# A change to a kernel

A Trainium2 kernel in Tile for eight cores. Each change is traced through the code before it is run; then its result is given, and at the end why.

## The inputs

From the reference program:

~~~python
D_MODEL = 1024
BATCH = 1
SEQ = 1024
DEPTH = 1
N_META = 16
DN_HEAD_DIM = 128
DN_HEADS = D_MODEL // DN_HEAD_DIM
DN_KEY_DIM = DN_HEADS * DN_HEAD_DIM
DN_VAL_DIM = DN_HEADS * DN_HEAD_DIM
QKV_DIM = 2 * DN_KEY_DIM + DN_VAL_DIM
DN_CONV = 4
CHUNK = 64
LEAD_PAD = (-N_META) % CHUNK
POOL_GROUPS = 4
POOL_WINDOWS = (2, 4, 8, 16)
POOL_GROUP_DIM = D_MODEL // 8
POOL_WIDTH = POOL_GROUPS * POOL_GROUP_DIM
POOL_OUT_GROUP = D_MODEL // POOL_GROUPS
N_BRANCHES = 2
SPLIT_SIZES = (QKV_DIM, DN_VAL_DIM, DN_HEADS, DN_HEADS, POOL_WIDTH, N_BRANCHES * D_MODEL)
IN_DIM = QKV_DIM + DN_VAL_DIM + 2 * DN_HEADS + POOL_WIDTH + N_BRANCHES * D_MODEL
D_FF = 256 * ((8 * D_MODEL // 3 + 255) // 256)
FFN_CONV = 3
NORM_EPS = 1e-6
kernel_name = 'hybrid_gdn_pool_meta_block'
_drawn_inputs = setup_float32
def setup_float32(seed: int = 0) -> dict:
    key = jax.random.key(0)
    ks = jax.random.split(key, 16)
    f32 = jnp.float32
    def normal(k, shape, scale):
        return jax.random.normal(k, shape, f32) * scale
    x = normal(ks[0], (BATCH, SEQ, D_MODEL), 1.0)
    meta_tokens = normal(ks[1], (N_META, D_MODEL), 1.0)
    norm_mix = 1.0 + normal(ks[2], (DEPTH, D_MODEL), 0.02)
    w_in = normal(ks[3], (DEPTH, D_MODEL, IN_DIM), D_MODEL ** -0.5)
    conv_qkv = normal(ks[4], (DEPTH, DN_CONV, QKV_DIM), DN_CONV ** -0.5)
    a_log = jnp.log(jax.random.uniform(ks[5], (DEPTH, DN_HEADS), f32, 1.0, 16.0))
    dt = jnp.exp(jax.random.uniform(ks[6], (DEPTH, DN_HEADS), f32, math.log(1e-3), math.log(1e-1)))
    dt_bias = dt + jnp.log(-jnp.expm1(-dt))
    head_norm = 1.0 + normal(ks[7], (DEPTH, DN_HEAD_DIM), 0.02)
    w_pool = normal(ks[8], (DEPTH, POOL_GROUPS, POOL_GROUP_DIM, POOL_OUT_GROUP), POOL_GROUP_DIM ** -0.5)
    pool_scale = 1.0 + normal(ks[9], (DEPTH, D_MODEL), 0.02)
    w_out = normal(ks[10], (DEPTH, D_MODEL, D_MODEL), D_MODEL ** -0.5)
    norm_ffn = 1.0 + normal(ks[11], (DEPTH, D_MODEL), 0.02)
    w_up = normal(ks[12], (DEPTH, D_MODEL, 2 * D_FF), D_MODEL ** -0.5)
    conv_ffn = normal(ks[13], (DEPTH, FFN_CONV, 2 * D_FF), FFN_CONV ** -0.5)
    w_down = normal(ks[14], (DEPTH, D_FF, D_MODEL), D_FF ** -0.5)
    norm_final = 1.0 + normal(ks[15], (D_MODEL,), 0.02)
    return {'x': x, 'meta_tokens': meta_tokens, 'norm_mix': norm_mix, 'w_in': w_in,
            'conv_qkv': conv_qkv, 'a_log': a_log, 'dt_bias': dt_bias, 'head_norm': head_norm,
            'w_pool': w_pool, 'pool_scale': pool_scale, 'w_out': w_out, 'norm_ffn': norm_ffn,
            'w_up': w_up, 'conv_ffn': conv_ffn, 'w_down': w_down, 'norm_final': norm_final}
def setup_float32(seed=0):
    import zlib
    import numpy as np
    out = dict(_drawn_inputs(seed))
    spreads = {}
    factors = {'norm_mix': 3.842,
     'head_norm': 27.535,
     'pool_scale': 22.164,
     'norm_ffn': 15.14,
     'norm_final': 8.173}
    for name, (base, spread) in spreads.items():
        noise = np.random.default_rng([zlib.crc32(name.encode()), seed]).standard_normal(out[name].shape)
        drawn = base * np.exp(spread * noise) if base else spread * noise
        out[name] = __import__('jax').numpy.asarray(drawn.astype(out[name].dtype))
    for name, factor in factors.items():
        out[name] = (out[name] * factor).astype(out[name].dtype)
    return out
def setup_inputs():
    return {k: jnp.asarray(v).astype(jnp.bfloat16) for k, v in setup_float32(0).items()}
~~~

## The kernel

This version passes the check below. Parts that the changes do not touch are left out, as marked.

~~~python
import numpy as np
import ml_dtypes
from concourse import mybir
import concourse.bass as bass
from concourse.libnrt import PhysicalAddress, get_dma_mask_from_physical, logical_to_physical_core_id
BF = mybir.dt.bfloat16
EN = mybir.EngineType
F32 = mybir.dt.float32
U16 = mybir.dt.uint16
ACT = mybir.ActivationFunctionType
ALU = mybir.AluOpType
EPS = 1e-6
# ... lines 13 to 51 left out
def kernel(tc, ins, outs):
    nc = tc.nc
    out = outs[0]
    V, S, T, G = nc.vector, nc.scalar, nc.tensor, nc.gpsimd
    cb_np, triu_np, masks_np, bands_np = _consts()
    cb_d = nc.inline_tensor(cb_np, name="cbf")
# ... lines 58 to 61 left out
    with tc.sbuf_pool(name="cst", bufs=1) as C, tc.sbuf_pool(name="wts", bufs=1) as W, tc.tile_pool(name="dr", bufs=1, space=bass.MemoryType.DRAM) as DR:
        apool = tc.sbuf_pool(name="apool", bufs=1)
        A = apool.__enter__()
# ... lines 65 to 72 left out
        wq = A.tile([128, 8, 384], BF, name="wq")
        def load_x(c):
            nc.sync.dma_start(out=xs[c][:] if c < 4 else xs[c], in_=xv[128 * c:128 * (c + 1), :])
        cbf = C.tile([128, 256], BF, name="cbf")
# ... lines 77 to 80 left out
        wt = A.tile([128, 8, 512], BF, name="wt")
# ... lines 82 to 113 left out
        lm = A.tile([128, 7, 2, 128], U16, name="lm")
        nc.sync.dma_start(out=lm[:].rearrange("p a b c -> p (a b c)"), in_=masks_d[:, :])
        for i, off in enumerate((pid * 128 + 3072, pid * 128 + 4624, pid * 128 + 5648, (pid // 2) * 128 + 4112)):
            nc.sync.dma_start(out=wt[:, :, 128 * i:128 * (i + 1)], in_=win_v[:, :, bass.ds(off, 128)])
        hnb = A.tile([128, 128], BF, name="hnb")
# ... lines 119 to 121 left out
        wp = A.tile([128, 128], BF, name="wp")
        nc.sync.dma_start(out=wp[:], in_=ins["w_pool"][0, 0])
        psb = A.tile([128, 128], BF, name="psb")
# ... lines 125 to 151 left out
        gns = C.tile([128, 28], F32, name="gns")
# ... lines 153 to 155 left out
        xT = A.tile([128, 8, 8, 128], BF, name="xT")
        with tc.psum_pool(name="pb", bufs=3) as PB, tc.psum_pool(name="p1", bufs=1) as P1P, tc.psum_pool(name="p2", bufs=2) as P2P, \
                tc.psum_pool(name="pm", bufs=2) as PM, \
                tc.sbuf_pool(name="wk", bufs=1) as K, tc.sbuf_pool(name="wr", bufs=2) as KR, tc.sbuf_pool(name="sm", bufs=3) as M:
            def big(shape, dt=F32):
                return PB.tile(shape, dt, name="big", tag="big")
            def mm(shape, dt=F32):
                return PM.tile(shape, dt, name="mm", tag="mm")
# ... lines 164 to 180 left out
            def front_dg(c):
                n = 16 if c < 0 else 128
                dgs[c] = KR.tile([128, 128], BF, name="dg")
                V.tensor_scalar(dgs[c][0:n, 0:n], cbf[0:n, 0:n], rstds[c][0:n, :], None, ALU.mult)
            def front_tr(c):
                n, xt = toks(c)
                if c < 0:
                    pxs[c] = [mm([128, 4, n]) for h in range(2)]
                elif c in (0, 2):
                    pxs[c] = [big([128, 4, n]) for h in range(2)]
                else:
                    pxs[c] = [P2P.tile([128, 4, n], F32, name="px", tag="p2") for h in range(2)]
                for k in range(8):
                    T.matmul(pxs[c][k // 4][:, k % 4, :], xt[:, 128 * k:128 * (k + 1)], dgs[c][0:n, 0:n], start=True, stop=True)
            def front_ev(c, eng=(0, 1)):
                for h in range(2):
                    dst = xTm[:, 4 * h:4 * h + 4, 0:16] if c < 0 else xT[:, c, 4 * h:4 * h + 4, :]
                    if eng[h]:
                        S.copy(dst, pxs[c][h][:])
                    else:
                        V.tensor_copy(dst, pxs[c][h][:])
            def front(c):
                front_dg(c)
                front_tr(c)
                front_ev(c)
            GM, G0, G1 = ("m", 16, 1, 0, 8), ("a", 128, 4, 16, 0), ("b", 128, 4, 528, 4)
            qkb = {g[0]: K.tile([128, 3, g[1] * g[2]], BF, name="qkb" + g[0]) for g in (GM, G0, G1)}
            egb, D, DD, qd, kbv, NQ, qs, rk, vq, kbs, kbe, kds, WU, NG = ({} for _ in range(14))
            KQV = (1, 0, 2)
# ... lines 210 to 212 left out
            pps, pgcs, pDs, pcs, ths, sqs, pBs = ({} for _ in range(7))
            def proj_mm(g, i):
                nm, n, m, off, _ = g
# ... lines 216 to 220 left out
                c0 = (off - 16) // 128
# ... lines 222 to 224 left out
            def proj_ev(g, i):
                nm, n, m, off, _ = g
                src = pps[nm, i][:] if nm == "m" else pps[nm, i][:].rearrange("p c t -> p (c t)")
                dst = pre[:, i, 3 + off:3 + off + n * m]
                if i == 0:
                    V.tensor_copy(dst, src)
                else:
                    S.copy(dst, src)
            def proj(g, parts=KQV):
                for i in parts:
                    proj_mm(g, i)
                    proj_ev(g, i)
            def gates_mm(pab, lo, cs):
                for c in cs:
                    for k in range(8):
                        T.matmul(pab[:, c - lo, :], xTm[:, k, :] if c == 8 else xT[:, c, k, :], wab[:, k, :], start=(k == 0), stop=(k == 7))
            def gates_0(pab, lo, hi):
                v = {a: b[:, lo:hi] for a, b in f9.items()}
                V.tensor_scalar(v["x1"], pab[:, :, 0], ea[:, 1:2], None, ALU.add)
                S.activation(v["tb"], pab[:, :, 1], ACT.Tanh, scale=0.5)
                S.activation(v["ab"], v["x1"], ACT.Abs)
                S.activation(v["e"], v["ab"], ACT.Exp, scale=-1.0)
            def gates_1(lo, hi):
                v = {a: b[:, lo:hi] for a, b in f9.items()}
                G.tensor_scalar(v["hb"], v["tb"], 0.25, 0.25, ALU.mult, ALU.add)
                G.tensor_scalar(v["nb"], v["tb"], -0.5, -0.5, ALU.mult, ALU.add)
                V.tensor_scalar(v["y"], v["e"], -0.307, 1.0, ALU.mult, ALU.add)
                V.tensor_tensor(v["y"], v["y"], v["e"], ALU.mult)
                S.activation(v["E"], v["y"], ACT.Exp)
                V.tensor_scalar(v["w"], v["e"], 1.0, None, ALU.add)
                V.tensor_tensor(v["de"], v["w"], v["E"], ALU.add)
                V.reciprocal(v["de"], v["de"])
                V.tensor_tensor(v["nu"], v["w"], v["E"], ALU.subtract)
                V.tensor_tensor(v["nu"], v["nu"], v["de"], ALU.mult)
                V.scalar_tensor_tensor(v["nu"], v["nu"], 2.0, v["y"], ALU.mult, ALU.add)
                V.scalar_tensor_tensor(v["nu"], v["x1"], 0.0, v["nu"], ALU.max, ALU.add)
                V.tensor_tensor(v["g"], v["nu"], nea[:, lo:hi], ALU.mult)
            def gates_2(lo, hi):
                v = {a: b[:, lo:hi] for a, b in f9.items()}
                pgc = mm([128, 2, hi - lo])
                T.matmul(pgc[:, 0], triuf, v["g"], start=True, stop=True)
                T.matmul(pgc[:, 1], ones[:], v["g"], start=True, stop=True)
                V.tensor_copy(e27[:, 0:2, lo:hi], pgc[:])
                V.tensor_scalar(v["ng"], e27[:, 0, lo:hi], -1.0, None, ALU.mult)
            def gates_3(lo, hi):
                V.tensor_tensor(e27[:, 2, lo:hi], e27[:, 1, lo:hi], e27[:, 0, lo:hi], ALU.subtract)
                S.activation(x27[:, :, lo:hi], e27[:, :, lo:hi], ACT.Exp)
            def decay_mm(g):
                nm, n, m, off, gc = g
                p = pDs[nm] = big([128, m, n])
                for j in range(m):
                    T.matmul(p[:, j, :], f9["g"][0:n, gc + j:gc + j + 1].to_broadcast([n, 128]), triuf[0:n, 0:n], start=(j == 0), stop=True, skip_group_check=True)
                egb[nm] = K.tile([128, m, n], BF, name="egb" + nm, tag="egbm" if nm == "m" else "egb")
                S.activation(egb[nm][:], p[:], ACT.Exp)
            def decay_mask(g):
                nm, n, m, off, gc = g
                T.matmul(pDs[nm][0:n], cbf[0:n, 0:n], cbf[0:n, 128:128 + n].unsqueeze(1).to_broadcast([n, m, n]), start=False, stop=True, skip_group_check=True)
                D[nm] = K.tile([128, m, n], BF, name="D" + nm, tag="Dm" if nm == "m" else "D")
            def decay_D(g):
                nm, n, m, off, gc = g
                for j in range(m):
                    S.activation(D[nm][0:n, j, :], pDs[nm][0:n, j, :], ACT.Exp, bias=f9["ng"][0:n, gc + j:gc + j + 1])
            def decay_q(g):
                nm, n, m, off, gc = g
                qd[nm] = K.tile([128, m, n], BF, name="qd" + nm)
                G.tensor_tensor(qd[nm][:], qkb[nm][:, 1, :].rearrange("p (j t) -> p j t", t=n), egb[nm][:], ALU.mult)
            def decay(g):
                decay_mm(g)
                decay_mask(g)
                decay_q(g)
                decay_D(g)
            def conv_mm(g, s):
                nm, n, m, off, gc = g
                N, i = n * m, KQV[s]
                p = pcs[nm, s] = big([128, N])
                for j in range(4):
                    T.matmul(p[:], diag[:, 4 * i + j, :], pre[:, i, off + j:off + j + N], start=(j == 0), stop=(j == 3))
            def conv_th(g, s):
                nm, n, m, off, gc = g
                th = KR.tile([128, n * m], BF, name="th" + nm, tag="thm" if nm == "m" else "th")
                S.activation(th[:], pcs[nm, s][:], ACT.Tanh, scale=0.5)
                V.scalar_tensor_tensor(qkb[nm][:, s, :], th[:], 1.0, pcs[nm, s][:], ALU.add, ALU.mult)
            def conv_sq(g, s):
                nm, n, m, off, gc = g
                q = qkb[nm]
                sqs[nm, s] = KR.tile([128, n * m], BF, name="sq" + nm, tag="sqm" if nm == "m" else "sq")
                if s == 0:
                    rk[nm] = K.tile([128, m], F32, name="rk" + nm)
                    qs[nm] = K.tile([128, 2, m], F32, name="qs" + nm)
                    S.activation(sqs[nm, s][:], q[:, 0, :], ACT.Square)
                else:
                    G.tensor_tensor(sqs[nm, s][:], q[:, 1, :], q[:, 1, :], ALU.mult)
            def conv_ps(g, s):
                nm, n, m, off, gc = g
                ps = mm([128, m])
                for j in range(m):
                    T.matmul(ps[0:n, j:j + 1], sqs[nm, s][:, n * j:n * (j + 1)], onesb[:, 0:1], start=True, stop=True)
                V.tensor_scalar(qs[nm][0:n, s, :], ps[0:n], 4 * EPS, None, ALU.add)
                if s == 0:
                    G.tensor_tensor(rk[nm][0:n], qs[nm][0:n, 0, :], mhalf[0:n, 0:m], ALU.pow)
            def conv(g, s):
                conv_mm(g, s)
                conv_th(g, s)
                if s < 2:
                    conv_sq(g, s)
                    conv_ps(g, s)
            def kk_0(g):
                nm, n, m, off, gc = g
                kbs[nm] = K.tile([128, m], F32, name="kbs" + nm)
                G.tensor_tensor(kbs[nm][0:n], rk[nm][0:n], f9["nb"][0:n, gc:gc + m], ALU.mult)
                DD[nm] = K.tile([128, m, 2, n], BF, name="DD" + nm, tag="DDm" if nm == "m" else "DD")
                V.tensor_tensor(DD[nm][0:n, :, 1, :], D[nm][0:n], rk[nm][0:n].unsqueeze(2).to_broadcast([n, m, n]), ALU.mult)
                NQ[nm] = K.tile([128, m, 3, 128], BF, name="NQ" + nm)
            def kk_1(g):
                nm, n, m, off, gc = g
                pB = big([128, m, n])
                for j in range(m):
                    T.matmul(pB[0:n, j, :], kbs[nm][0:n, j:j + 1].to_broadcast([n, n]), identf[0:n, 0:n], start=(j == 0), stop=True, skip_group_check=True)
                V.tensor_tensor(DD[nm][0:n, :, 0, :], DD[nm][0:n, :, 1, :], pB[0:n], ALU.mult)
            def kk_2(g, j0):
                nm, n, m, off, gc = g
                q = qkb[nm]
                w = min(2, m)
                p = P2P.tile([128, w, 2, n], F32, name="p2", tag="p2")
                for j in range(w):
                    js = slice(n * (j0 + j), n * (j0 + j + 1))
                    T.matmul(p[0:n, j], q[:, 0, js], q[:, 0:2, js], start=True, stop=True)
                V.tensor_tensor(NQ[nm][0:n, j0:j0 + w, 0:2, 0:n], p[0:n], DD[nm][0:n, j0:j0 + w], ALU.mult)
            def kk(g):
                kk_0(g)
                kk_1(g)
                for j0 in range(0, g[2], 2):
                    kk_2(g, j0)
            def kv(g):
                nm, n, m, off, gc = g
                q = qkb[nm]
                kds[nm] = K.tile([128, m], F32, name="kds" + nm)
                G.tensor_tensor(kds[nm][0:n], rk[nm][0:n], x27[0:n, 2, gc:gc + m], ALU.mult)
                kbe[nm] = K.tile([128, m], F32, name="kbe" + nm)
                G.tensor_tensor(kbe[nm][0:n], kbs[nm][0:n], x27[0:n, 0, gc:gc + m], ALU.mult)
                vq[nm] = K.tile([128, m], F32, name="vq" + nm)
                G.tensor_scalar(vq[nm][0:n], qs[nm][0:n, 1, :], 128 * EPS, 0.0, ALU.mult, ALU.add)
                pk = big([128, m, 2, 128], BF)
                for i in range(2):
                    for j in range(m):
                        T.transpose(pk[0:n, j, i, :], q[:, 2 * i, n * j:n * (j + 1)], ident)
                kbv[nm] = K.tile([128, m, 2, 128], BF, name="kbv" + nm)
                V.tensor_tensor(kbv[nm][0:n, :, 0, :], pk[0:n, :, 0, :], kbe[nm][0:n].unsqueeze(2).to_broadcast([n, m, 128]), ALU.mult)
                for j in range(m):
                    S.mul(NQ[nm][0:n, j, 2, :], pk[0:n, j, 0, :], kds[nm][0:n, j:j + 1])
                    S.mul(kbv[nm][0:n, j, 1, :], pk[0:n, j, 1, :], f9["hb"][0:n, gc + j:gc + j + 1])
                WU[nm] = K.tile([128, m, 2, 128], BF, name="WU" + nm)
                NG[nm] = K.tile([128, m, 2, 128], BF, name="NG" + nm)
            TXs = {}
            p1t = P1P.tile([128, 2, 2, 128], F32, name="p1t")
            p1n = [0]
            def inv_init(g, j0, w):
                nm, n = g[0], g[1]
# ... lines 383 to 403 stand in the diff
                    if not last:
                        T.matmul(p2[0:n, j, 0, :], TX[0:n, j, 1, :], P1[0:n, j], start=True, stop=True)
                    T.matmul(p2[0:n, j, 1, :], P1[0:n, j], TX[0:n, j, 1, :], start=True, stop=True)
# ... lines 407 to 413 stand in the diff
                        V.tensor_copy(TX[hi, :, 0, lo], p2[hi, :, 0, lo])
# ... lines 415 to 430 stand in the diff
                    T.matmul(p[:, j, 0, :], ident, qd[nm][:, j0 + j, :], start=False, stop=True, skip_group_check=True)
                S.copy(NG[nm][:, j0:j0 + w], p[:])
            states = {}
            Sfs = {}
            def scan(c):
                g = GM if c < 0 else (G0 if c < 4 else G1)
                nm, n, m, off, gc = g
                j = 0 if c < 0 else c % 4
                pS = mm([128, 128])
                T.matmul(pS[:], NQ[nm][0:n, j, 2, :], WU[nm][0:n, j, 1, :], start=True, stop=(c < 0))
                Sb = K.tile([128, 128], BF, name=f"Sb{c + 1}")
                Sf = KR.tile([128, 128], F32, name="Sf")
                if c < 0:
                    V.tensor_copy(Sb[:], pS[:])
                    V.tensor_copy(Sf[:], pS[:])
                else:
                    T.matmul(pS[:], NG[nm][:, j, 1, :], states[c][:], start=False, stop=True)
                    gt = x27[:, 1, gc + j:gc + j + 1]
                    V.scalar_tensor_tensor(Sb[:], Sfs[c][:], gt, pS[:], ALU.mult, ALU.add)
                    if c < 6:
                        V.scalar_tensor_tensor(Sf[:], Sfs[c][:], gt, pS[:], ALU.mult, ALU.add)
                states[c + 1] = Sb
                Sfs[c + 1] = Sf
            gz, yb, pins = {}, {}, {}
            tts, pTs = {}, {}
            def tok_a(c):
                n = 16 if c < 0 else 128
# ... lines 458 to 463 stand in the diff
                zz = KR.tile([128, 128], BF, name="zz")
                V.scalar_tensor_tensor(zz[0:n, :], tt[0:n, 0:128], 1.0, p[0:n, 0:128], ALU.add, ALU.mult)
                pin = KR.tile([128, 128], BF, name="pin", bufs=4)
                S.copy(pin[0:n, :], p[0:n, 384:512])
                pins[c] = pin
                G.tensor_tensor(zz[0:n, :], zz[0:n, :], hnb[0:n, :], ALU.mult)
                gz[c] = K.tile([128, 128], BF, name=f"gz{c + 1}")
                G.tensor_tensor(gz[c][0:n, :], tt[0:n, 128:256], zz[0:n, :], ALU.mult)
                G.tensor_tensor(gz[c][0:n, :], gz[c][0:n, :], zz[0:n, :], ALU.add)
            def tok_b(c):
                n = 16 if c < 0 else 128
                pin = pins[c]
                pp = mm([128, 128])
                if c < 0:
                    T.matmul(pp[:, 0:n], pin[0:n, :], band[0:16, 384:400], start=True, stop=True)
                else:
                    T.matmul(pp[:], pin[:], band[:, 0:128], start=True, stop=False)
                    if c == 0:
                        T.matmul(pp[:], pins[-1][0:16, :], band[0:16, 256:384], start=False, stop=True)
                    else:
                        T.matmul(pp[:], pins[c - 1][:], band[:, 128:256], start=False, stop=True)
                pTs[c] = KR.tile([128, 128], BF, name="pT")
                S.copy(pTs[c][:, 0:n], pp[:, 0:n])
            def tok_c(c):
                n = 16 if c < 0 else 128
                py = mm([128, 128])
# ... lines 490 to 521 stand in the diff
                if h:
                    S.copy(snd[:, c0 + 1:c0 + 1 + h, 0:2], py[:, 0:h, n - 2:n])
            def gain(w):
                return gns[:, 0:8].unsqueeze(2).to_broadcast([128, 8, w])
            def dummy(x, n):
                p = big([128, 512])
                for i in range(n):
                    T.matmul(p[:], x[:, 0:128], x[:, 512:1024], start=True, stop=True)
            def diags(i):
                G.tensor_tensor(diag[:, 4 * i:4 * i + 4, :], ident.unsqueeze(1).to_broadcast([128, 4, 128]),
                                gns[:, 16 + i:28:3].unsqueeze(2).to_broadcast([128, 4, 128]), ALU.mult)
            ea = K.tile([128, 2], F32, name="ea")
            with tc.manual_schedule(engines={EN.PE, EN.DVE, EN.Activation, EN.Pool}):
                for c in (0, -1, 1, 2, 3):
# ... lines 536 to 539 left out
                front_dg(0)
                front_tr(0)
                front_dg(1)
                front_ev(0, (0, 0))
                dummy(xs[0], 2)
                front_tr(1)
                pg = mm([128, 28], BF)
                T.transpose(pg[:], gn[:], cbf[0:28, 0:28])
                front_dg(2)
                front_ev(1, (1, 1))
                dummy(xs[0], 2)
                front_tr(2)
                V.tensor_copy(gns[:], pg[:])
                front_dg(3)
                front_ev(2, (1, 1))
                front_dg(-1)
                dummy(xs[0], 1)
                front_tr(3)
                V.tensor_tensor(wq[:, :, 128:256], wq[:, :, 128:256], gain(128), ALU.mult)
                G.tensor_tensor(wab[:], wab[:], gain(2), ALU.mult)
                G.tensor_copy(ea[:, 1:2], adt[:, 1:2])
                diags(1)
                diags(0)
                front_tr(-1)
                front_ev(3)
                pab = mm([128, 4, 2])
                gates_mm(pab, 0, range(4))
                S.activation(ea[:, 0:1], adt[:, 0:1], ACT.Exp)
                front_ev(-1, (1, 1))
                proj_mm(G0, 1)
                gates_0(pab, 0, 4)
                V.tensor_tensor(wq[:, :, 0:128], wq[:, :, 0:128], gain(128), ALU.mult)
                G.tensor_scalar(ea[:, 0:1], ea[:, 0:1], -1.0, 0.0, ALU.mult, ALU.add)
                G.tensor_scalar(nea[:], trf[:, 128:137], ea[:, 0:1], 0.0, ALU.mult, ALU.add)
                gates_1(0, 4)
                G.tensor_tensor(wq[:, :, 256:384], wq[:, :, 256:384], gain(128), ALU.mult)
                proj_mm(GM, 1)
                proj_ev(G0, 1)
                proj_ev(GM, 1)
                front_sq(4)
                proj_mm(G0, 0)
                proj_mm(GM, 0)
                proj_ev(GM, 0)
                gates_2(0, 4)
                proj_ev(G0, 0)
# ... lines 585 to 588 left out
                front_dg(4)
                inv_init(G0, 0, 2)
                inv_init(G0, 2, 2)
                conv_mm(G0, 0)
                conv_th(G0, 0)
                front_tr(4)
                conv_mm(G0, 1)
                conv_sq(G0, 0)
                front_dg(5)
                front_ev(4, (0, 1))
                conv_ps(G0, 0)
                conv_th(G0, 1)
                decay_mm(G0)
                front_tr(5)
                decay_mask(G0)
                decay_D(G0)
                front_ev(5, (0, 0))
                kk_0(G0)
                conv_sq(G0, 1)
                kk_1(G0)
                decay_q(G0)
                kk_2(G0, 0)
                kk_2(G0, 2)
                proj_mm(G0, 2)
                front_sq(6)
                front_rs(6)
                front_sq(7)
                front_rs(7)
                proj_ev(G0, 2)
                inv_init(G1, 0, 2)
# ... lines 619 to 718 stand in the diff
                V.tensor_copy(cfs[:, j, :], pc[:])
        apool.__exit__(None, None, None)
        V.tensor_scalar(warm[:], snd[:, 7, 129:130], 0.0, 1.0, ALU.mult, ALU.add)
        S.activation(warm[:], warm[:], ACT.Sqrt)
        with tc.collective(replica_groups=GROUPS, shared_outs=[rcv[:]], sems=1) as cc:
            inc = cc.remote_dma_broadcast_einops(rcv[:], snd[:], remote_sem=cc.sems[0], rearrange="R p S f -> S p R f")
            cc.wait_inc(cc.sems[0], inc, acquire=[rcv[:]])
        with tc.psum_pool(name="ph", bufs=2) as PH, tc.psum_pool(name="pu", bufs=4) as PU, tc.psum_pool(name="pd", bufs=1) as PD, \
                tc.sbuf_pool(name="wb", bufs=1, reuse_waits="tile") as B, tc.sbuf_pool(name="wf", bufs=4, reuse_waits="tile") as F:
            wd = B.tile([128, NF, 1024], BF, name="wd")
            wd_v = ins["w_down"][0].rearrange("(k p) e -> p k e", p=128)
            for j in range(NRES, 11):
                wu.append(B.tile([128, 8, 2, 256], BF, name=f"wu{j}"))
            for j in range(11):
                G.tensor_copy(wd[0:1, 2 * j, 0:1], rcv[0:1, 0, 0:1])
                nc.sync.dma_start(out=wd[:, 2 * j:2 * j + 2, :], in_=wd_v[:, 2 * j:2 * j + 2, :])
                if 3 <= j < 3 + 11 - NRES:
                    jj = NRES + j - 3
                    G.tensor_copy(wu[jj][0:1, 0, :, 0:1], rcv[0:1, 0, 0:2].unsqueeze(2))
# ... lines 738 to 748 left out
            for t in range(8):
                ph = PH.tile([128, 130], F32, name="ph")
                T.matmul(ph[:, 2:130], xo[:, 128 * t:128 * (t + 1)], ident, start=True, stop=False, skip_group_check=True)
                T.matmul(ph[:, 0:2], xh[:, 128 * t:128 * (t + 1)], cbf[0:2, 0:2], start=False, stop=False, skip_group_check=True)
                for r in range(8):
                    T.matmul(ph[:], wo[:, r, 128 * t:128 * (t + 1)], rcv[:, r, :], start=False, stop=(r == 7), skip_group_check=True)
                S.copy(hT[:, t, :], ph[:])
                V.tensor_tensor(hq[:, t, :], hT[:, t, :], hT[:, t, :], ALU.mult)
                V.tensor_scalar(hg[:, t, :], hT[:, t, :], gns[:, 8 + t:9 + t], None, ALU.mult)
# ... lines 758 to 761 left out
            S.activation(rms[:], pss[:], ACT.Sqrt, scale=1.0 / 1024, bias=epsc[:])
            S.activation(warm[:], rms[:, 0:1], ACT.Silu)
            rsb = B.tile([128, 130], BF, name="rsb")
            with nc.allow_low_precision(reason="the scale multiplies bf16 activations"):
# ... lines 766 to 774 left out
            for f in range(NF):
                cv = []
                for h in range(2):
# ... lines 778 to 782 left out
                    S.mul(t0[:], pu[:, 0:128], cfs[:, 0, ft:ft + 1])
                    t1 = F.tile([128, 128], F32, name=f"t1{h}")
                    V.scalar_tensor_tensor(t1[:], pu[:, 1:129], cfs[:, 1, ft:ft + 1], t0[:], ALU.mult, ALU.add)
                    t2 = F.tile([128, 128], BF, name=f"t2{h}")
                    V.scalar_tensor_tensor(t2[:], pu[:, 2:130], cfs[:, 2, ft:ft + 1], t1[:], ALU.mult, ALU.add)
                    cv.append(t2)
                sg = F.tile([128, 128], BF, name="sg")
                S.activation(sg[:], cv[0][:], ACT.Silu)
# ... lines 791 to 797 left out
            for h in range(2):
                hs = slice(512 * h, 512 * (h + 1))
                ho = slice(512 * (1 - h), 512 * (2 - h))
                S.activation(junk[:, hs], pd[:, hs], ACT.Square, scale=1.0 / 32, accum_out=sf[:, h:h + 1])
                V.tensor_tensor(pdn[:, ho], pd[:, ho], nfin[:, ho], ALU.mult)
            G.tensor_scalar(sf[:, 2:3], sf[:, 0:1], sf[:, 1:2], EPS, ALU.add, ALU.add)
            G.tensor_tensor(sf[:, 3:4], sf[:, 2:3], mhalf[:, 0:1], ALU.pow)
            fin = [B.tile([128, 512], BF, name=f"fin{h}") for h in range(2)]
            V.tensor_scalar(fin[0][:], pdn[:, 0:512], sf[:, 3:4], None, ALU.mult)
            S.mul(fin[1][:], pdn[:, 512:1024], sf[:, 3:4])
            ga = [B.tile([128, 8, 512], BF, name=f"ga{h}") for h in range(2)]
            for h in range(2):
                G.tensor_copy(ga[h][0:1, 0, 0:1], uT[0:1, 7, 0:1])
                G.memset(ga[h][:], 0.0)
# ... lines 812 to 825 left out
~~~

## The check

Each version is built for the chip and then run in the instruction-level simulator with its race detector on. The run must end, and the outputs must be finite and agree with the reference within bounds. A version can fail by a data race, a semaphore race, a deadlock, NaN or inf, wrong values, a read of memory that it has not written, or a refusal by the build. The simulator fills memory that was never written with NaN and refuses most reads of bytes that still belong to an earlier tile. Tile gives a tile its slot at its first write; tiles of one tag take their slots in the order in which the code first writes them, while other ready work may be reordered; a deadlock over slots is found when the kernel is built.

## Change 1, to the kernel above

~~~diff
--- before.py
+++ after.py
@@ -383,21 +383,28 @@
                 TX = K.tile([128, w, 2, n], BF, name=f"TX{nm}{j0}")
                 TXs[nm, j0] = TX
                 G.tensor_copy(TX[0:n], cbf[0:n, 0:n].unsqueeze(1).unsqueeze(1).to_broadcast([n, w, 2, n]))
-            def inv_level(g, j0, w, l, L):
+            P1s = {}
+            def inv_1(g, j0, l):
                 nm, n = g[0], g[1]
+                w = min(2, g[2])
                 TX, nq = TXs[nm, j0], NQ[nm]
                 p1 = p1t[:, p1n[0] % 2, 0:w, 0:n]
                 p1n[0] += 1
                 for j in range(w):
                     T.matmul(p1[0:n, j], nq[0:n, j0 + j, 0, 0:n], cbf[0:n, 0:n] if l == 0 else TX[0:n, j, 0, :], start=True, stop=True)
-                def msk(i):
-                    return lm[0:n, l, i, 0:n].unsqueeze(1).to_broadcast([n, w, n])
                 if l == 0:
+                    def msk(i):
+                        return lm[0:n, l, i, 0:n].unsqueeze(1).to_broadcast([n, w, n])
                     V.copy_predicated(TX[0:n, :, 0, :], msk(0), p1[0:n])
                     V.copy_predicated(TX[0:n, :, 1, :], msk(1), nq[0:n, j0:j0 + w, 0, 0:n])
                     return
                 P1 = KR.tile([128, w, n], BF, name="P1" + nm, tag="P1m" if nm == "m" else "P1", bufs=3)
                 S.copy(P1[0:n], p1[0:n])
+                P1s[nm, j0] = P1
+            def inv_2(g, j0, l):
+                nm, n = g[0], g[1]
+                w, L = min(2, g[2]), 7 if n == 128 else 4
+                TX, P1 = TXs[nm, j0], P1s[nm, j0]
                 p2 = P2P.tile([128, w, 2, n], F32, name="p2", tag="p2")
                 last = l == L - 1
                 for j in range(w):
@@ -407,7 +414,7 @@
                 if last and n == 128:
                     S.copy(TX[0:64, :, 1, 64:128], p2[0:64, :, 1, 64:128])
                 elif last:
-                    V.copy_predicated(TX[0:n, :, 1, :], msk(1), p2[0:n, :, 1, :])
+                    V.copy_predicated(TX[0:n, :, 1, :], lm[0:n, l, 1, 0:n].unsqueeze(1).to_broadcast([n, w, n]), p2[0:n, :, 1, :])
                 elif l == 5:
                     for b in (0, 64):
                         lo, hi = slice(b, b + 32), slice(b + 32, b + 64)
@@ -415,16 +422,16 @@
                         S.copy(TX[lo, :, 1, hi], p2[lo, :, 1, hi])
                 else:
                     V.copy_predicated(TX[0:n], lm[0:n, l, :, 0:n].unsqueeze(1).to_broadcast([n, w, 2, n]), p2[0:n])
-            def wung(g, j0, w):
-                nm, n, m, off, gc = g
+            def wung_w(g, j0):
+                nm, n, w = g[0], g[1], min(2, g[2])
                 TX = TXs[nm, j0]
-                p = P2P.tile([128, w, 2, 128], F32, name="p2", tag="p2")
+                p = big([128, w, 2, 128])
                 for j in range(w):
                     T.matmul(p[0:n, j], TX[0:n, j, 1, :], kbv[nm][0:n, j0 + j], start=True, stop=True)
                 S.copy(WU[nm][0:n, j0:j0 + w], p[0:n])
-                if nm == "m":
-                    return
-                p = P2P.tile([128, w, 2, 128], F32, name="p2", tag="p2")
+            def wung_n(g, j0):
+                nm, n, w = g[0], g[1], 2
+                p = big([128, w, 2, 128])
                 for j in range(w):
                     wj = WU[nm][0:n, j0 + j, 0, :]
                     T.matmul(p[:, j], wj, NQ[nm][0:n, j0 + j, 1:3, :], start=True, stop=False, skip_group_check=True)
@@ -458,6 +465,8 @@
                 p = big([128, 512])
                 for k in range(8):
                     T.matmul(p[0:n, :], xTm[:, k, 0:16] if c < 0 else xT[:, c, k, :], wt[:, k, :], start=(k == 0), stop=(k == 7))
+                    if k < 7:
+                        yield
                 tt = KR.tile([128, 384], BF, name="tt", bufs=3)
                 tts[c] = tt
                 S.activation(tt[0:n, :], p[0:n, 0:384], ACT.Tanh, scale=0.5)
@@ -490,32 +499,36 @@
                 T.matmul(py[0:n, :], pTs[c][:, 0:n], wp[:], start=True, stop=True)
                 yb[c] = K.tile([128, 128], BF, name=f"yb{c + 1}")
                 V.scalar_tensor_tensor(yb[c][0:n, :], tts[c][0:n, 256:384], 1.0, py[0:n, :], ALU.add, ALU.mult)
-            def outp(cs):
+            OP = {}
+            def outp_o(cs):
                 g = GM if cs[0] < 0 else (G0 if cs[0] < 4 else G1)
                 nm, n, m, off, gc = g
-                j0 = max(cs[0], 0) % 4
                 w = len(cs)
                 po = big([128, w, 128])
                 so = M.tile([128, w], F32, name="so", tag=f"so{w}")
-                for i, c in enumerate(cs):
-                    j = j0 + i
-                    T.matmul(po[0:n, i, :], NQ[nm][0:n, j, 1, 0:n], WU[nm][0:n, j, 1, :], start=True, stop=(c < 0))
+                for j, c in enumerate(cs):
+                    T.matmul(po[0:n, j, :], NQ[nm][0:n, j, 1, 0:n], WU[nm][0:n, j, 1, :], start=True, stop=(c < 0))
                     if c >= 0:
-                        T.matmul(po[0:n, i, :], NG[nm][:, j, 0, :], states[c][:], start=False, stop=True)
+                        T.matmul(po[0:n, j, :], NG[nm][:, j, 0, :], states[c][:], start=False, stop=True)
                     osq = KR.tile([128, 128], BF, name="osq")
-                    S.activation(osq[0:n, :], po[0:n, i, :], ACT.Square, scale=128 ** -0.5, accum_out=so[0:n, i:i + 1])
+                    S.activation(osq[0:n, :], po[0:n, j, :], ACT.Square, scale=128 ** -0.5, accum_out=so[0:n, j:j + 1])
                 vo = M.tile([128, w], F32, name="vo", tag=f"vo{w}")
-                G.tensor_tensor(vo[0:n, :], so[0:n, :], vq[nm][0:n, j0:j0 + w], ALU.add)
+                G.tensor_tensor(vo[0:n, :], so[0:n, :], vq[nm][0:n, 0:w], ALU.add)
                 ro = M.tile([128, w], F32, name="ro", tag=f"ro{w}")
                 G.tensor_tensor(ro[0:n, :], vo[0:n, :], mhalf[0:n, 0:w], ALU.pow)
-                ya = K.tile([128, w, 128], BF, name="ya", tag=f"ya{w}", bufs=1 + (w == 1))
-                for i, c in enumerate(cs):
-                    V.scalar_tensor_tensor(ya[0:n, i, :], po[0:n, i, :], ro[0:n, i:i + 1], gz[c][0:n, :], ALU.mult, ALU.mult)
-                py = big([128, w, 128])
+                ya = K.tile([128, w, 128], BF, name="ya", tag=f"ya{w}")
+                for j, c in enumerate(cs):
+                    OP[c] = (po[0:n, j, :], ro[0:n, j:j + 1], ya[0:n, j, :])
+            def outp_y(cs):
+                for c in cs:
+                    n = 16 if c < 0 else 128
+                    V.scalar_tensor_tensor(OP[c][2], OP[c][0], OP[c][1], gz[c][0:n, :], ALU.mult, ALU.mult)
+            def outp_t(cs):
+                n, w, c0 = (16 if cs[0] < 0 else 128), len(cs), cs[0]
+                py = P2P.tile([128, w, 128], F32, name="py", tag="p2")
                 for i, c in enumerate(cs):
                     T.matmul(py[:, i, 0:n], yb[c][0:n, :], cbf[0:n, 0:n], start=True, stop=False)
-                    T.matmul(py[:, i, 0:n], ya[0:n, i, :], cbf[0:n, 0:n], start=False, stop=True)
-                c0 = cs[0]
+                    T.matmul(py[:, i, 0:n], OP[c][2], cbf[0:n, 0:n], start=False, stop=True)
                 if c0 >= 0:
                     S.copy(snd[:, c0:c0 + w, 2:130], py[:])
                 h = w if c0 + w < 8 else w - 1
@@ -619,100 +632,196 @@
                 inv_init(G1, 2, 2)
                 inv_init(GM, 0, 1)
             gates_3(0, 4)
-            conv_ps(G0, 1)
-            proj(GM, (2,))
-            conv(G0, 2)
-            front(6)
-            front(7)
-            pab = mm([128, 5, 2])
-            gates_mm(pab, 4, range(4, 9))
-            def inv(g, l):
-                if g[0] == "m":
-                    inv_level(g, 0, 1, l, 4)
-                else:
-                    inv_level(g, 0, 2, l, 7)
-                    inv_level(g, 2, 2, l, 7)
-            def tok_step(i):
+            def each(fn, *args):
+                fn(*args)
+                yield
+            def second():
+                conv_ps(G0, 1)
+                proj(GM, (2,))
+                yield
+                pab = mm([128, 5, 2])
+                for c in (6, 7):
+                    front_dg(c)
+                    front_tr(c)
+                    yield
+                    if c == 6:
+                        conv_mm(G0, 2)
+                        yield
+                        yield
+                        yield
+                        conv_th(G0, 2)
+                    front_ev(c, (0, 1))
+                for c in (4, 5, 6, 7, 8):
+                    gates_mm(pab, 4, (c,))
+                    if c == 6:
+                        yield
+                yield
+                gates_0(pab, 4, 9)
+                gates_1(4, 9)
+                yield from proj_it(1)
+                yield from proj_it(0)
+                gates_2(4, 9)
+                gates_3(4, 9)
+                for s in range(3):
+                    conv_mm(GM, s)
+                    conv_th(GM, s)
+                yield
+                yield from conv_it(0)
+                conv_sq(G1, 0)
+                decay_mm(G1)
+                yield
+                yield
+                yield
+                yield from conv_it(1)
+                conv_ps(G1, 0)
+                yield
+                yield from proj_it(2)
+                decay_mask(G1)
+                decay_D(G1)
+                yield
+                kk_0(G1)
+                conv_sq(G1, 1)
+                kk_1(G1)
+                yield
+                yield
+                yield
+                decay_q(G1)
+                yield from conv_it(2)
+                kk_2(G1, 0)
+                yield
+                kk_2(G1, 2)
+                yield
+                for s in range(2):
+                    conv_sq(GM, s)
+                    conv_ps(GM, s)
+                conv_ps(G1, 1)
+                yield
+                decay(GM)
+                yield
+                kk(GM)
+            def proj_it(i):
+                c0 = 4
+                p = pps["b", i] = big([128, 4, 128])
+                for k in range(8):
+                    T.matmul(p[:], wq[:, k, 128 * i:128 * (i + 1)], xT[:, c0:c0 + 4, k, :], start=(k == 0), stop=(k == 7))
+                    yield
+                proj_ev(G1, i)
+            def conv_it(s):
+                conv_mm(G1, s)
+                yield
+                yield
+                yield
+                yield
+                conv_th(G1, s)
+            def tok_it(i):
                 if i <= 7:
-                    tok_a(i)
+                    yield from tok_a(i)
+                    yield
                 if -1 <= i - 1 <= 7:
                     tok_b(i - 1)
+                    yield
                 if -1 <= i - 2:
                     tok_c(i - 2)
-            inv(G0, 0)
-            proj(G1, (1,))
-            gates_0(pab, 4, 9)
-            gates_1(4, 9)
-            gates_2(4, 9)
-            gates_3(4, 9)
-            inv(G0, 1)
-            proj(G1, (0,))
-            conv(G1, 0)
-            inv(G0, 2)
-            proj(G1, (2,))
-            gnw = K.tile([128, 8], F32, name="gnw")
-            V.tensor_copy(gnw[0:1, 0:1], NQ["a"][0:1, 3, 1, 0:1])
-            V.tensor_copy(gnw[:], gns[:, 0:8])
-            for k in range(8):
-                V.tensor_scalar(wt[:, k, :], wt[:, k, :], gnw[:, k:k + 1], None, ALU.mult)
-            conv(G1, 1)
-            for i in range(3):
-                conv(GM, i)
-            inv(G0, 3)
-            decay(G1)
-            conv(G1, 2)
-            kk(G1)
-            inv(G0, 4)
-            decay(GM)
-            kk(GM)
-            inv(G1, 0)
-            G.tensor_scalar(hnb[:], hnb[:], 0.25, 0.0, ALU.mult, ALU.add)
-            G.tensor_tensor(wp[:], wp[:], psb[:], ALU.mult)
-            G.tensor_scalar(wp[:], wp[:], 0.5, 0.0, ALU.mult, ALU.add)
-            tok_step(-1)
-            inv(GM, 0)
-            kv(G0)
-            inv(G0, 5)
-            inv(G1, 1)
-            inv(GM, 1)
-            kv(GM)
-            tok_step(0)
-            inv(G0, 6)
-            inv(G1, 2)
-            inv(GM, 2)
-            wung(G0, 0, 2)
-            kv(G1)
-            inv(G1, 3)
-            inv(GM, 3)
-            wung(GM, 0, 1)
-            wung(G0, 2, 2)
-            tok_step(1)
-            scan(-1)
-            inv(G1, 4)
-            scan(0)
-            tok_step(2)
-            scan(1)
-            inv(G1, 5)
-            scan(2)
-            tok_step(3)
-            scan(3)
-            inv(G1, 6)
-            outp([-1])
-            wung(G1, 0, 2)
-            tok_step(4)
-            scan(4)
-            wung(G1, 2, 2)
-            tok_step(5)
-            scan(5)
-            outp([0, 1, 2, 3])
-            tok_step(6)
-            scan(6)
-            tok_step(7)
-            outp([4, 5])
-            tok_step(8)
-            tok_step(9)
-            outp([6])
-            outp([7])
+            def rest():
+                yield from each(kv, G0)
+                yield
+                yield
+                yield
+                yield from each(kv, GM)
+                yield from tok_it(-1)
+                yield from each(kv, G1)
+                yield
+                yield
+                yield
+                yield from tok_it(0)
+                wung_w(G0, 0)
+                yield
+                wung_w(G0, 2)
+                yield
+                yield from tok_it(1)
+                wung_n(G0, 0)
+                yield
+                wung_n(G0, 2)
+                yield
+                for i in range(2, 10):
+                    yield from tok_it(i)
+            def meta():
+                inv_1(GM, 0, 0)
+                yield
+                for l in range(1, 4):
+                    inv_1(GM, 0, l)
+                    yield
+                    inv_2(GM, 0, l)
+                    yield
+                wung_w(GM, 0)
+                yield
+                for c in range(-1, 4):
+                    scan(c)
+                    yield
+            with tc.manual_schedule(engines={EN.PE}):
+                bulk = second()
+                def fill(k):
+                    for _ in range(k):
+                        next(bulk, None)
+                def pair(fn, g, *a):
+                    fn(g, 0, *a)
+                    fn(g, 2, *a)
+                gnw = K.tile([128, 8], F32, name="gnw")
+                for l in range(7):
+                    pair(inv_1, G0, l)
+                    if l == 2:
+                        G.tensor_copy(gnw[0:1, 0:1], TXs["a", 2][0:1, 1, 1, 0:1])
+                        G.tensor_copy(gnw[:], gns[:, 0:8])
+                        for k in range(8):
+                            G.tensor_scalar(wt[:, k, :], wt[:, k, :], gnw[:, k:k + 1], 0.0, ALU.mult, ALU.add)
+                        G.tensor_scalar(hnb[:], hnb[:], 0.25, 0.0, ALU.mult, ALU.add)
+                        G.tensor_tensor(wp[:], wp[:], psb[:], ALU.mult)
+                        G.tensor_scalar(wp[:], wp[:], 0.5, 0.0, ALU.mult, ALU.add)
+                    if l > 0:
+                        fill(3)
+                        pair(inv_2, G0, l)
+                    fill(5)
+                for _ in bulk:
+                    pass
+                bulk = rest()
+                chain = meta()
+                for l in range(7):
+                    pair(inv_1, G1, l)
+                    next(chain, None)
+                    if l > 0:
+                        fill(3)
+                        pair(inv_2, G1, l)
+                        next(chain, None)
+                    fill(5)
+                pair(wung_w, G1)
+                next(chain, None)
+                fill(4)
+                pair(wung_n, G1)
+                for _ in chain:
+                    fill(4)
+                fill(2)
+                outp_o([-1])
+                scan(4)
+                outp_y([-1])
+                fill(4)
+                scan(5)
+                outp_o([0, 1, 2, 3])
+                fill(4)
+                scan(6)
+                outp_t([-1])
+                fill(6)
+                outp_y([0, 1, 2, 3])
+                outp_o([4, 5, 6, 7])
+                fill(6)
+                outp_t([0, 1, 2, 3])
+                for _ in bulk:
+                    pass
+                outp_y([4, 5])
+                outp_t([4, 5])
+                outp_y([6])
+                outp_t([6])
+                outp_y([7])
+                outp_t([7])
             for j in range(3):
                 pc = mm([128, 44], BF)
                 T.transpose(pc[:], cf[:, j, :], cbf[0:44, 0:44])
~~~

### Trace

**Step 1. Hunks in order.**
- `inv_level` splits into `inv_1` (writes a half of `p1t`, then TX at level 0, otherwise tile P1) and `inv_2` (tag "p2", writes TX). The new dict `P1s` carries P1 between them.
- The last-level mask of `inv_2` is spelled out from `lm`.
- `wung` splits into `wung_w` (writes WU) and `wung_n` (writes NG). Both move from tag "p2" to "big".
- `tok_a` becomes a generator that yields after matmuls k = 0..6.
- `outp` splits into `outp_o`, `outp_y` and `outp_t`. The `py` tile moves from "big" to "p2", and views are kept in `OP`.
- The straight program after `gates_3(0, 4)` becomes generators `second`, `rest` and `meta`, interleaved by `fill` and `next(chain)` under `manual_schedule(engines={EN.PE})`. The scaling of `wt`, with `gnw`, moves to GpSimd.

**Step 2. inv_1 and inv_2.** Does each `P1s[nm, j0]` hold the right level? Each pair runs `inv_1` for j0 = 0 and 2, then `inv_2` for both, within one l. P1 has `bufs=3` and two are alive, so a slot is free. "P1m" is a separate tag. The two `p1t` halves share one bank, but it is one tile, and Tile serialises same-bank accesses of two engines within a tensor. The explicit mask `lm[0:n, l, 1, 0:n]` equals the old `msk(1)`. L is 7 for n = 128 and 4 for n = 16, as the old calls passed. This closes.

**Step 3. First loop against `second()`.** Do the two "p2" slots lock? At l = 0, `fill(5)` ends on the third bare yield after `conv_mm(G0, 2)`, with both px tiles of `front_tr(6)` unread. At l = 1, `fill(3)` first runs `conv_th`, `front_ev(6, ...)` and `front_tr(7)`, then `front_ev(7)` and gates for 4, 5, 6, then gates 7, 8. Only then comes `inv_2`, which takes p2. Every reader is emitted before the next claim.

Then `proj_it(1)` spends its 8 yields as 5 + 3, and `proj_it(0)` likewise. The next fill(5) covers `gates_2`, `gates_3`, the GM convolutions and `conv_it(0)` up to its last yield. At l = 4, `decay_mm(G1)` takes a big slot that stays until `decay_D(G1)` at l = 6. In between, `conv_it(1)` and `proj_it(2)` each hold one, so at most two of three slots are held together. `kk_1` follows `decay_D`. The remainder is drained by `for _ in bulk: pass`. No slot cycle shows here.

**Step 4. gnw, wt, hnb, wp.** Are operands legal and written? `TXs["a", 2]` has shape [128, 2, 2, 128], so `[0:1, 1, 1, 0:1]` is inside it and was written by `inv_init(G0, 2, 2)`. `gnw` is then overwritten whole from `gns`. All operands are SBUF, so GpSimd's prohibition on PSUM does not apply. The scaling is emitted at l = 2 of the first loop, while `tok_a` and `tok_c` run only from `rest()`. Closed by `bulk = rest()` standing after that loop.

**Step 5. Chain calls in the second loop.** `meta()` gives, by call number: 1 = inv_1 level 0; 2 to 7 = levels 1 to 3, two each; 8 = `wung_w(GM, 0)`; 9 = scan(-1); 10 = scan(0); 11 = scan(1); 12, 13 = scan(2), scan(3).

The loop makes one call at l = 0 and two at each later l. So l = 1 makes 2, 3; l = 2 makes 4, 5; l = 3 makes 6, 7; l = 4 makes 8, 9. At l = 5 the first call, right after `pair(inv_1, G1, l)` and before that level's `fill(3)`, is number 10: scan(0). Fills done before it are 5 + 4 × (3 + 5) = 37.

**Step 6. What has `rest()` emitted after 37 resumptions?**
- kv(G0): yield 1; three bare yields: 2 to 4.
- kv(GM): 5.
- tok_it(-1): seven yields in tok_a, 6 to 12, one after it, 13. The tests `-1 <= i - 1` and `-1 <= i - 2` are false for i = -1.
- kv(G1): 14; bare yields 15 to 17.
- tok_it(0): 18 to 24, 25, then tok_b(-1) with 26. tok_c is skipped since i - 2 = -2.
- wung_w(G0, 0): 27. wung_w(G0, 2): 28.
- tok_it(1): 29 to 35, 36, then tok_b(0) with 37.
- Resumption 38 would run tok_c(-1) and `wung_n(G0, 0)`; 39 runs `wung_n(G0, 2)`.

So the generator is parked at yield 37, just before `wung_n(G0, 0)`.

**Step 7. Does scan(0) need what `wung_n(G0, 0)` writes?** For c = 0, g = G0, nm = "a", j = 0. It reads `NQ["a"][.., 0, 2, :]` (written by kv(G0)) and `WU["a"][.., 0, 1, :]` (yield 27). Since c >= 0 it also emits `T.matmul(pS[:], NG[nm][:, j, 1, :], states[c][:], start=False, stop=True)`. The only printed writer of NG is `S.copy(NG[nm][:, j0:j0 + w], p[:])` in `wung_n`. kv only creates the tile: `NG[nm] = K.tile(...)`. Hence the Python name exists and nothing raises a KeyError, but no byte of NG["a"] has been written when the read is emitted.

Could scheduling rescue it? No. Dependencies come from program order, so the later copy is a write after this read, and PE order is fixed by `manual_schedule`. The `wung_n` matmuls stand behind scan(0) on PE as well. The tile has no earlier write from which it would even have a slot. The old code had `wung(G0, 0, 2)`, which wrote NG too, before `scan(0)`.

**Step 8. Is the count robust?** Could `fill` act on an old `bulk`? `fill` reads the enclosing name, and `bulk = rest()` rebinds it, so all 37 count against `rest()`. The `second()` leftovers were drained first. In tok_a, `if k < 7: yield` gives seven yields, and `tok_it` adds one. The total 4 + 1 + 8 + 4 + 9 + 2 + 9 = 37 holds. scan(1) is call 11, after `fill(3)` has passed 38 and 39, so only scan(0) is early.

**Step 9. Remaining places.** In the tail, `outp_o([0, 1, 2, 3])` holds one big slot until `outp_y`. `outp_o([4, 5, 6, 7])` comes after that and holds one while tok_a uses the others. Its `states[7]` comes from scan(6), emitted earlier. The views in `OP` are set before `outp_y` uses them. `vq[..][0:n, 0:w]` matches w = 4 and w = 1. The `py` tile on "p2" holds at most [128, 4, 128] F32, one bank. No second fault appears there.

**Step 10. Weighing.** One fault is certain on every schedule: scan(0) multiplies by NG["a"] one resumption before its first write. Expected first sign is a read of a tile never written. If the builder instead turned the missing slot into a wait cycle it would be a deadlock, and if the read ran it would bring NaN. The forecast is the unwritten read.

Verdict before the run: it reads memory that it has not written, or goes out of bounds (chance of passing: 4 in 100).

### Result

The version read memory that it had not written, or went out of bounds.

~~~text
concourse.bass_interp.WorkerFailure: Worker process crashed during simulation: 1 (exit code 1), 2 (exit code 1), 3 (exit code 1), 4 (exit code 1), 5 (exit code 1), 6 (exit code 1), 7 (exit code 1), 8 (exit code 1)
Worker 1 raised RuntimeError: Attempt to read data for sbuf tensor NGa_1085 (id: 167) accessed memory that's uninitialized
(The other workers' errors are in this exception's `raised`, and on stderr.)
~~~

## Trying a fix

Steps 5 to 7 already found this fault. The message's tensor NGa_1085 is the tile `NG["a"]`: call 10 of `meta()` emits `scan(0)` after 37 resumptions of `rest()`, and `wung_n(G0, 0)` is in resumption 38. Workers 1 to 8 all stop on it. The repair must put that writer first.

~~~diff
--- before.py
+++ after.py
@@ -756,4 +756,5 @@
                 wung_w(GM, 0)
                 yield
+                yield
                 for c in range(-1, 4):
                     scan(c)
~~~

The extra yield makes `scan(0)` call 11, after 40 resumptions, so `wung_n(G0, 0)` (38) and `wung_n(G0, 2)` (39) precede every scan that reads them. `scan(3)` becomes call 14, after `pair(wung_w, G1)` and still before `scan(4)`; no `fill` count changes. Later counts give `gz[3]` at 56 against 73 and `yb[3]` at 76 against 79. The risk is a second fault that the early stop hid, such as a slot deadlock or race in the tail. Chance of passing: 85 in 100.

The patched version passed the check.

The run confirms that one added yield in `meta()` suffices; the patched version was not run on a chip. This cures the fault: `wung_n(G0, 0)` now really precedes `scan(0)`, with no line of the change undone. It gives up a little of the early start of the state chain: `scan(-1)` to `scan(3)` each come one chain call later, though `scan(0)` alone was early. The later counts hold; no other place to mend shows. One sentence above says more than the message does: it prints the error of worker 1 alone and gives only exit code 1 for the others. That workers 2 to 8 stopped on the same read is inferred from the order in which the code emits the instructions, which is the same on every core.

## Why change 1 failed

Dependencies follow the order in which the generators emit instructions, so a write emitted after a read cannot supply it. `K.tile(...)` in `kv` gives only a Python object to index, so nothing failed while the kernel was traced. Before the change the straight code called `wung(G0, 0, 2)`, whose second half made this write, ahead of `scan(0)`.

A chip would be harmed too (not run): the matmul would consume bytes that `wung_n` had not yet produced and carry them into every later state.

The trace in hindsight. The forecast was right. Steps 5, 6 and 7 decided it, with the call number, the count of yields and the quoted read, and they hold. The result settles the doubt left open in step 10, unwritten read against slot deadlock or NaN: the build went through and the simulator stopped at the read. The patched version passed with a change of emission order alone, so no second fault that the check can see was hidden behind the first. The deciding lines were all printed.

To carry over. When straight code is split into generators advanced by counted steps, count the resumptions made before each consumer and check that the producer's resumption number is no larger; a tile created in one helper and written in another does not show the gap by name.
